# A change to a kernel

A Trainium2 kernel in raw Bass. Each change is traced through the code before it is run; then its result is given, and at the end why.

## The inputs

From the reference program:

~~~python
D_MODEL = 1024
BATCH = 1
SEQ = 512
DEPTH = 2
DEC_BATCH = 8
DEC_SEQ = 4
PAST_LEN = 1024
PAGE_SIZE = 128
N_BRANCH = 4
D_BR = D_MODEL // N_BRANCH
HEAD_DIM = 64
N_HEADS = D_BR // HEAD_DIM
CONV_W = 3
POOL_WINDOWS = (2, 4, 8, 16)
POOL_GROUP = D_BR // len(POOL_WINDOWS)
POOL_CTX = max(POOL_WINDOWS) - 1
RANK_W = D_MODEL // 16
RANK_A = D_MODEL // 16
RANK_G = D_MODEL // 8
D_CONV_IN = 3 * D_BR
D_RWKV_IN = 3 * D_BR + RANK_W + RANK_A + RANK_G
D_POOL_IN = D_BR
D_SB_IN = 3 * D_BR
D_IN = D_CONV_IN + D_RWKV_IN + D_POOL_IN + D_SB_IN
IN_SPLITS = (D_CONV_IN, D_CONV_IN + D_RWKV_IN, D_CONV_IN + D_RWKV_IN + D_POOL_IN)
RWKV_SPLITS = (D_BR, 2 * D_BR, 3 * D_BR, 3 * D_BR + RANK_W, 3 * D_BR + RANK_W + RANK_A)
D_FF = ((8 * D_MODEL // 3 + 127) // 128) * 128
N_MOD = 9
SB_BLOCK = 128
SB_BIAS_INIT = -8.0
EPS = 1e-6
LNX_EPS = 64e-5
kernel_name = 'hybrid_conv_rwkv7_pool_stickbreak_step'
~~~

The reference program's inputs, by name, type and shape:

~~~text
x_prompt: float32 [1, 512, 1024]
x_sample: float32 [8, 4, 1024]
c_prompt: float32 [1, 1024]
c_sample: float32 [8, 1024]
cache_k: float32 [2, 80, 128, 4, 64]
cache_v: float32 [2, 80, 128, 4, 64]
page_table: int32 [8, 8]
state_conv: float32 [2, 8, 2, 256]
state_shift: float32 [2, 8, 1024]
state_wkv: float32 [2, 8, 4, 64, 64]
state_pool: float32 [2, 8, 15, 256]
ada_w: float32 [2, 1024, 9216]
ada_b: float32 [2, 9216]
norm_g: float32 [2, 3, 1024]
w_ffn_up: float32 [2, 2, 1024, 5632]
w_ffn_down: float32 [2, 2, 2816, 1024]
w_in: float32 [2, 1024, 2816]
conv_w: float32 [2, 3, 256]
rwkv_mu: float32 [2, 1024]
rwkv_w0: float32 [2, 256]
rwkv_w2: float32 [2, 64, 256]
rwkv_a0: float32 [2, 256]
rwkv_a2: float32 [2, 64, 256]
rwkv_g2: float32 [2, 128, 256]
rwkv_k_k: float32 [2, 256]
rwkv_k_a: float32 [2, 256]
rwkv_r_k: float32 [2, 256]
rwkv_lnx_g: float32 [2, 256]
rwkv_lnx_b: float32 [2, 256]
pool_w: float32 [2, 4, 64, 64]
pool_scale: float32 [2, 256]
q_norm_g: float32 [2, 64]
k_norm_g: float32 [2, 64]
sb_bias: float32 [2, 4]
w_gate: float32 [2, 4, 1024, 1024]
w_branch: float32 [2, 4, 256, 1024]
w_out: float32 [2, 1024, 1024]
~~~

## The kernel

This version passes the check below. Parts that the changes do not touch are left out, as marked.

~~~python
from contextlib import ExitStack
import numpy as np
import concourse.bass as bass
from concourse import mybir
F32 = mybir.dt.float32
I32 = mybir.dt.int32
ALU = mybir.AluOpType
ACT = mybir.ActivationFunctionType
P = 128
D_MODEL, DEPTH = 1024, 2
KT = D_MODEL // P
TP, NSEQ, TD = 512, 8, 4
TS = NSEQ * TD
T = TP + TS
HALF = T // 2
# ... lines 16 to 95 left out
SPLIT = (2, 10)
PLAIN_FILLS = FILLS - 4 * (SPLIT[1] - SPLIT[0])
SPLIT_PE = {"B00": 1, "B11": 2, "B10": 3}
SPLIT_ACT = {n: i + 1 for i, n in enumerate(("first", "g11", "g22", "g21", "g12"))}
SPLIT_DVE = {n: i + 1 for i, n in enumerate(("U2", "U3", "m11", "c22", "c21", "m22", "c12", "m21", "m12"))}
def plain_fill(f):
    return f if f < 4 * SPLIT[0] else f - 4 * (SPLIT[1] - SPLIT[0])
# ... lines 103 to 115 left out
    before = [(a, b, c) for a in range(DEPTH) for b in range(2) for c in range(1, PAIRS + 1)
              if (a, b, c) < (l, f, r) and chunk_of(a, b, c) is not None]
# ... lines 118 to 121 left out
    before = [1 for a in range(DEPTH) for b in range(3) if (a, b) < (l, n) and norm_chunk(a, b) is not None]
# ... lines 123 to 146 left out
           ("gate", 24, 2 * FILLS), ("gate_b", 8, 8), ("out", 4, 4),
           ("up1", FT, FT), ("down1", DOWN, DOWN)] for l in range(DEPTH)]
UNIT0, UNITS = {}, 0
for _n, _k in (("up0", SINGLE), ("down0", DOWN), ("gate_b", 4), ("out", 4), ("up1", SINGLE), ("down1", DOWN)):
    UNIT0[_n] = UNITS
    UNITS += _k
LOAD0, PART0 = [{} for _ in range(DEPTH)], [{} for _ in range(DEPTH)]
LOADS = PARTS = 0
for _l in range(DEPTH):
    for _n, _k, _m in STAGES[_l]:
        LOAD0[_l][_n], PART0[_l][_n] = LOADS, PARTS
        LOADS, PARTS = LOADS + _k, PARTS + _m
TURNS_AT = {("in", 4): (0,), ("in", 8): (1, 2), ("in", 9): (3,), ("in", 10): (4,), ("gate", 0): (5,),
            ("gate", 1): (6,), ("gate", 2): (7,)}
def load_number(l, stage, i):
    return LOAD0[l][stage] + i
def unit_of(stage, i):
    return UNIT0[stage] + i
def in_half(n):
    j, c, hf = n // 4, n // 2 % 2, n % 2
    return (j, c, hf) if j else (j, hf, c)
def last_part(l, stage, n):
    if stage == "in":
        k = 4 * n + 4
    elif stage == "gate":
        k = n // 2 * 8 + 7 + n % 2
# ... lines 173 to 179 stand in the diff
    def upto(self, layer, n):
        return layer * (self.per_layer * self.unit) + (n * self.unit + self.credit)
def build(nc, xT, cT, cst_d, lp_d, pages_d, w_ada, w_up, w_down, w_in, w_gate, w_branch, w_out,
          cache_d, o_y, o_k, o_v, o_conv, o_shift, o_wkv, o_pool):
    ctx = ExitStack()
    with ctx:
        def sb(name, shape, dt=F32):
            return ctx.enter_context(nc.sbuf_tensor(name, shape, dt))
        def signal(name, per_layer, credit=0, unit=1):
            return Signal(ctx.enter_context(nc.semaphore(name)), per_layer, credit, unit)
        x = sb("x", [P, KT, T])
        u = sb("u", [P, KT, T])
        proj = sb("proj", [P, NIN, T])
        y = sb("y", [P, KT, T])
        ring = sb("ring", [P, R, PANEL])
        masked_room = sb("masked_room", [P, 16 * P])
        cst = sb("cst", [P, NCST])
        lp = sb("lp", [P, NLP])
        mod = sb("mod", [P, 72, 9])
        mod_a = sb("mod_a", [P, 24, 9])
        csil = sb("csil", [P, KT, 32])
        stage_out = sb("stage_out", [P, 2 * 18 + 8 * 9 + 2 * 9 * CTX])
        pages = sb("pages", [1, NSEQ * NPAGE], I32)
        ws = sb("ws", [P, 10760])
        hid, merged = proj, proj
        so_conv = stage_out[:, 0:36].rearrange("p (f n) -> p f n", f=2)
# ... lines 206 to 288 left out
        split_first, split_second = (masked_room[:, 1024 + HALF * i:1024 + HALF * i + HALF] for i in (1, 2))
        split_third, split_gate = sig_d[:, 0, :], sig_d[:, 1, :]
# ... lines 291 to 337 left out
        ps = ctx.enter_context(nc.psum_tensor("ps", [P, 8, 512], F32))
# ... lines 339 to 344 left out
                v = stage_out[:, 0:HALF] if i == 3 else rtail[:, HALF * i:HALF * i + HALF]
                return v.rearrange("p (k n) -> p k n", k=2)
            n = 3 * (t - 1) + (0, 1, None, 2)[i]
            v = proj[:, 20 + n // 2, HALF * (n % 2):HALF * (n % 2) + HALF] if n < 4 else \
                u[:, n - 4, HALF:T] if n < 8 else last_inner[:, :]
            return v.rearrange("p (k n) -> p k n", k=2)
        def hid_sum(c, i, k):
            if c == 0 and (i, k) == (3, 3):
                return rs[:, 0:HALF]
            return hid_sums[c][:, HID_ROOM[4 * i + k] if c == 0 else 4 * i + k, :]
        def gate_sum(i, k):
            return rs[:, 0:HALF] if (i, k) == (3, 3) else hid_sums[0][:, 4 * i + k, :]
        def out_sum(i, k):
            return hid_sums[2][:, 4 * (0, 2, 3, 1)[i] + k, :]
        def split_tok(i, k):
            if i < 2:
                return split_t12[:, i, k, :]
            if i == 2:
                return split_t3[:, k, :]
            return split_t4a[:, k, :] if k < 3 else split_t4b
        def split_sums(l, g):
            gate, room = (load_number(l, "gate", 2 * g + i) % R for i in range(2))
            a21 = ring[:, gate, 0:4 * 256].rearrange("p (k m) -> p k m", k=4)[:, :, P:256]
            s1, s2, s4 = (ring[:, room, 512 * i:512 * i + 512].rearrange("p (k m) -> p k m", k=4) for i in (1, 2, 3))
            return s1, s2, a21, s4
        def split_act(engine, l, g, name):
# ... lines 371 to 376 stand in the diff
            engine.wait_ge(part.sem, part.upto(0, PART0[l]["gate"] + 8 * g + k))
        def seven_bank(d, p, j):
            return (7 * p + j + (7, 2, 7)[d]) % 8
        def pair_pe(engine, l, f, r, name):
            engine.wait_ge(pr_pe.sem, pr_pe.upto(l, (f * PAIRS + r - 1) * len(PAIR_PE) + PAIR_PE[name]))
        def pair_act(engine, l, f, r, name):
            engine.wait_ge(pr_act.sem, pr_act.upto(l, (f * PAIRS + r - 1) * len(PAIR_ACT) + PAIR_ACT[name]))
        def pair_dve(engine, l, f, r, name):
            engine.wait_ge(pr_dve.sem, pr_dve.upto(l, (f * PAIRS + r - 1) * len(PAIR_DVE) + PAIR_DVE[name]))
        def pair_sums(engine, l, f, r, name):
            engine.wait_ge(pr_pool.sem, pr_pool.upto(l, pair_pool(f, r, name)))
        def panel_wait(engine, l, stage, i):
            n = load_number(l, stage, i)
            engine.wait_ge(loaded[n % R].sem, loaded[n % R].upto(0, n // R + 1))
            return n % R
        def slot(h):
            return 2 * (h % 2) + h // 2
        def gate_bank(f):
            return 6 if f == 5 else 4
        def squares(k):
            return sq[:, 0, :] if k == 0 else sq[:, 1, :] if k % 2 else gt[:, 0, :]
        def pair(b):
            return ps[:, 2 * b:2 * b + 2, 0:HALF]
        def halves(v):
            return v.rearrange("p (a n) -> p a n", a=2)
# ... lines 402 to 406 left out
        def settled(bank=None):
            if bank is None:
                nc.vector.memset(pause_col(), 0.0)
            else:
                nc.tensor.matmul(ps[:, bank, 0:1], cst[:, ONES:ONES + P], cst[:, 0:1], start=True, stop=True)
# ... lines 412 to 449 left out
        sq_done = signal("squares", 24)
        sq_sum = signal("squares_added", 3 * 5)
        sum_done = signal("square_sums", 3)
        rt_done = signal("roots", 4)
        un_done = signal("normed", 32)
        up_done = signal("u_prompt", 32)
        us_done = signal("u_sample", 3)
        t_sums = signal("token_sums", 2 * 4)
        h_sums = signal("hidden_sums", 2 * 13)
        w_sums = signal("weight_sums", UNITS * 4)
        wi_pe = signal("block_products", UNITS * 7)
        dn_act = signal("seven_scalar", 3 * 4)
        dn_dve = signal("seven_vector", 3 * 4 * 7)
        g_sums = signal("gate_token_sums", 5)
        o_sums = signal("merged_sums", 4)
        branch_pe = signal("last_branch_products", 4)
        gb_act = signal("last_gate_scalar", 4 * 5)
        gb_dve = signal("last_gate_vector", 4 * 5)
        wi_act = signal("up_scalar", 2 * SINGLE * 3)
        wi_dve = signal("up_vector", 2 * SINGLE * 6)
        h_done = signal("hidden", 2 * FT, credit=2)
        x_done = signal("x_tiles", 24, credit=2)
        in_done = signal("proj_halves", 44)
        merge_done = signal("merged", 8)
        fill_gate = signal("half_gates", PLAIN_FILLS, credit=1)
        fill_sum = signal("half_merged", PLAIN_FILLS, credit=1)
# ... lines 476 to 481 stand in the diff
        kn_ready = signal("k_normed", 1)
        wkv_ready = signal("wkv_ready", 1)
        mix_done = signal("mix_done", 1, credit=1)
        pool_in = signal("pool_in", 1)
        pool_pe = signal("pool_products", 1)
        pool_out = signal("pool_out", 1)
        qk_sq = signal("qk_squares", 2)
        qk_sum = signal("qk_sums", 2)
        qk_ms = signal("qk_logs", 2)
        qk_rt = signal("qk_roots", 1)
        qk_turned = signal("qk_rows_exchanged", 4, unit=16)
        vt_pe = signal("v_turned", 1)
        vt_act = signal("v_tokens", 1)
        qp_done = signal("q_padded", 1)
        cache_used = signal("cache_used", 32 + 4, credit=4)
        at_pe = signal("att_products", 4 * 3)
        at_dve = signal("att_vector", 4 * 3)
        at_act = signal("att_scalar", 4 * 3)
        run_done = signal("key_block_sums", 4 * 2)
        se_pe = signal("sample_products", 4)
        se_dve = signal("sample_vector", 6)
        se_act = signal("sample_scalar", 3)
        RW_PE, RW_DVE, RW_ACT = 10 + 2 * 3 + 1, 8 + 2 * 2 + 1, 6 + 2
        rp_pe = signal("rwkv_pre_products", 4)
        rp_dve = signal("rwkv_pre_vector", 6)
        rp_act = signal("rwkv_pre_scalar", 8)
# ... lines 508 to 516 left out
        vec = signal("vector_chain", VEC_LINKS)
        act_own = signal("scalar_chain", ACT_LINKS)
        block = ctx.enter_context(nc.Block())
        def page_number(engine, n, pg):
            odd, hf, s = n // 8 % 2, n // 4 % 2, n % 4
            at_ = (2 * s + odd) * NPAGE + (NPAGE - 1 - (4 * hf + pg))
            return engine.value_load(pages[0:1, at_:at_ + 1], min_val=0, max_val=NPHYS - 1)
# ... lines 524 to 629 left out
        def _(pool):
            pool.dma_start(pages[:, :], pages_d).then_inc(pages_loaded.sem, 16)
            pool.wait_ge(pages_loaded.sem, 16)
            for l in range(DEPTH):
# ... lines 634 to 641 left out
                def block_sums(stage, place, unit, n):
# ... lines 643 to 651 left out
                    nc.gpsimd.tensor_tensor(sums[:, 0], a21, a22, ALU.add).then_inc(w_sums.sem, 1)
# ... lines 653 to 661 left out
                def first_pair_sums(f, r):
                    for a, (a11, a12, a21, a22) in enumerate(pair_blocks(f, r)):
                        nc.gpsimd.tensor_tensor(pair_s1[:, a], a21, a22, ALU.add).then_inc(pr_pool.sem, 1)
                def inner_sums(f, r, name, to, top, low):
                    nc.gpsimd.tensor_tensor(to[0], low[:, 0:2], low[:, 2:4], ALU.add).then_inc(pr_pool.sem, 1)
# ... lines 667 to 753 left out
                    pool.wait_ge(sp_sums.sem, sp_sums.upto(l, 2))
                    nc.gpsimd.tensor_tensor(split_t4a, b21[:, 0:3], split_t12[:, 1, 0:3], ALU.subtract).then_inc(sp_sums.sem, 1)
                    nc.gpsimd.tensor_tensor(split_t4b, b21[:, 3], split_t12[:, 1, 3], ALU.subtract).then_inc(sp_sums.sem, 1)
                    pool.wait_ge(rp_pe.sem, rp_pe.upto(l, 2))
                    pool.wait_ge(rp_dve.sem, rp_dve.upto(l, 1))
                    nc.gpsimd.tensor_tensor(split_t3, b22, b12, ALU.subtract).then_inc(sp_sums.sem, 1)
                def split_weight_sums(g):
                    s = panel_wait(pool, l, "gate", 2 * g)
                    panel_wait(pool, l, "gate", 2 * g + 1)
                    w = ring[:, s, :].rearrange("p (k m) -> p k m", k=KT)
                    a11, a12, a21, a22 = w[:, 0:4, 0:P], w[:, 4:8, 0:P], w[:, 0:4, P:256], w[:, 4:8, P:256]
                    s1, s2, s3, s4 = split_sums(l, g)
                    done = 4 * (g - SPLIT[0])
                    nc.gpsimd.tensor_tensor(s1, a21, a22, ALU.add).then_inc(sp_weights.sem, 1)
                    pool.wait_ge(sp_weights.sem, sp_weights.upto(l, done + 1))
                    nc.gpsimd.tensor_tensor(s2, s1, a11, ALU.subtract).then_inc(sp_weights.sem, 1)
                    nc.gpsimd.tensor_tensor(s3, a11, a21, ALU.subtract).then_inc(sp_weights.sem, 1)
                    pool.wait_ge(sp_weights.sem, sp_weights.upto(l, done + 2))
                    nc.gpsimd.tensor_tensor(s4, a12, s2, ALU.subtract).then_inc(sp_weights.sem, 1)
                weight_sums(0)
                pool.wait_ge(x_done.sem, x_done.upto(l, 8))
                cache_loads(0, 4)
                for to, at, ready in ((k_turned, P_K, kn_ready), (q_turned, P_Q, qp_done)):
                    pool.wait_ge(ready.sem, ready.upto(l, 1))
                    for a in (0, HD):
                        pool.dma_start(to[a:a + HD, :, :], proj[HD - a:P - a, at:at + 2, 0:TP])\
# ... lines 780 to 787 stand in the diff
                for p in range(4):
                    block_sums("out", p, unit_of("out", p), 4)
                weight_sums(1)
        @block.tensor
        def _(pe_):
            def mm(out, lhsT, rhs, start=True, stop=True, skip=False):
                return nc.tensor.matmul(out, lhsT, rhs, start=start, stop=stop, skip_group_check=skip)
            def cmat(at, n=P, rows=P):
                return cst[0:rows, at:at + n]
            def tile(b, w, c0, rhs, k0=0, nk=KT, ks=256, first=True, last=True):
                for k in range(nk):
                    for hf in range(2):
                        m = mm(ps[:, 2 * b + hf, 0:HALF], w[:, k * ks + c0:k * ks + c0 + P],
                               rhs[:, k0 + k, hf * HALF:hf * HALF + HALF],
                               start=first and k == 0, stop=last and k == nk - 1)
                return m
            def keep_clock(n, bank):
                for _ in range(n):
                    mm(ps[:, bank, 0:MASKS], cmat(ONES), cst[:, 0:MASKS])
            def panel(l, stage, i):
                return panel_wait(pe_, l, stage, i)
            def sum_squares(l, n):
                if n:
                    pe_.wait_ge(dn_act.sem, dn_act.upto(l, 4 * n))
                elif l:
                    pe_.wait_ge(dn_act.sem, dn_act.upto(l, 0))
                for step, k in enumerate((0, 6, 7)):
# ... lines 815 to 818 left out
                    for hf in range(2):
                        m = mm(ps[:, SUM_BANK[n] + hf, 0:HALF], cmat(ONES), squares(k)[:, hf * HALF:hf * HALF + HALF],
# ... lines 821 to 824 left out
            def modulation(l, w, n, done, bank=6):
# ... lines 826 to 828 left out
                for kk in range(2):
                    for j in range(4):
                        m = mm(ps[32 * j:32 * j + 32, bank, 0:256], csil[:, 2 * kp + kk, :],
# ... lines 832 to 854 left out
            def ffn(l, f):
# ... lines 856 to 873 left out
                def pair(r):
                    rooms = [load_number(l, f"up{f}", 2 * r + a) % R for a in range(2)]
                    def plain(bank, w, v, first, done):
                        for k in range(4):
                            m = mm(ps[:, bank, 0:HALF], w(k), v(k), start=first and k == 0, stop=k == 3, skip=True)
# ... lines 879 to 883 left out
                    def inner(bank, at, w, v, first=True):
                        for k in range(2):
                            m = mm(ps[:, bank, QUARTER * at:QUARTER * at + QUARTER], w(k), v(k),
# ... lines 887 to 965 left out
                def product(bank, w, v, first, frees=False, u0=None):
                    for k in range(4):
                        if u0 is not None:
                            wait_u(l, 2 * f, u0 + k + 1)
                        m = mm(ps[:, bank, 0:HALF], w(k), v(k), start=first and k == 0, stop=k == 3, skip=True)
# ... lines 971 to 1092 left out
            def last_gates(l, fill):
                def product(bank, w, v, first, frees=False):
                    for k in range(4):
                        m = mm(ps[:, bank, 0:HALF], w(k), v(k), start=first and k == 0, stop=k == 3, skip=True)
# ... lines 1097 to 1144 left out
            for l in range(DEPTH):
# ... lines 1146 to 1150 left out
                def halves_in(a, b):
                    for n in range(a, b):
                        j, c, hf = in_half(n)
# ... lines 1154 to 1160 left out
                        for k in range(KT):
                            if n == 0:
                                wait_u(l, 1, k + 1)
                            m = mm(ps[:, 4 + n % 2, 0:HALF], ring[:, load_number(l, "in", j) % R,
                                                                       k * 256 + c * P:k * 256 + c * P + P],
                                   u[:, k, hf * HALF:hf * HALF + HALF], start=k == 0, stop=k == KT - 1)
# ... lines 1167 to 1191 left out
                def fill(f, a=0, b=10):
                    g, c, hf = f // 4, f // 2 % 2, f % 2
                    slots = [load_number(l, "gate", 2 * g + i) % R for i in range(2)]
                    cols = slice(hf * HALF, hf * HALF + HALF)
                    for j in range(a, b):
                        gate = j < KT
                        if j in (0, KT) and f % 4 == 0:
                            panel(l, "gate", 2 * g + j // KT)
                        if j == 0:
                            if f == 4 * SPLIT[1]:
                                split_act(pe_, l, SPLIT[1] - 1, "g11")
                            pe_.wait_ge(fill_gate.sem, fill_gate.upto(l, plain_fill(f) - (f == 5)))
                        if j == KT:
                            if f == 4 * SPLIT[1]:
                                split_dve(pe_, l, SPLIT[1] - 1, "m12")
                            pe_.wait_ge(fill_sum.sem, fill_sum.upto(l, plain_fill(f)))
                        k = j if gate else j - KT
                        m = mm(ps[:, gate_bank(f) if gate else 5, 0:HALF],
                               ring[:, slots[not gate], k * 256 + c * P:k * 256 + c * P + P],
                               (u if gate else y)[:, k if gate else BRANCH_ROWS[f // 16] + k, cols],
                               start=k == 0, stop=j in (KT - 1, KT + 1))
                        if j in (KT - 1, KT + 1):
# ... lines 1214 to 1217 left out
                def split_fill(g, n):
                    gate, branch = (load_number(l, "gate", 2 * g + i) % R for i in range(2))
                    s1, s2, s3, s4 = split_sums(l, g)
                    ready = 4 * (g - SPLIT[0])
                    first = g == SPLIT[0]
# ... lines 1223 to 1230 left out
                    def product(bank, w, v, start):
                        for k in range(4):
                            m = mm(ps[:, bank, 0:HALF], w(k), v(k), start=start and k == 0, stop=k == 3, skip=True)
                        m.then_inc(part.sem, 1)
                    def branch_half(bank, c, hf):
                        for k in range(2):
                            m = mm(ps[:, bank, 0:HALF], ring[:, branch, k * 256 + c * P:k * 256 + c * P + P],
                                   y[:, BRANCH_ROWS[g // 4] + k, hf * HALF:hf * HALF + HALF], start=k == 0, stop=k == 1)
                        return m
                    if n == 0:
                        panel(l, "gate", 2 * g)
                        if first:
                            pe_.wait_ge(fill_gate.sem, fill_gate.upto(l, 4 * SPLIT[0]))
# ... lines 1244 to 1246 left out
                    elif n == 1:
                        pe_.wait_ge(sp_weights.sem, sp_weights.upto(l, ready + 2))
                        pe_.wait_ge(sp_sums.sem, sp_sums.upto(l, 2))
                        if not first:
                            split_dve(pe_, l, g - 1, "m21")
# ... lines 1252 to 1255 left out
                    elif n == 3:
                        pe_.wait_ge(sp_weights.sem, sp_weights.upto(l, ready + 3))
                        pe_.wait_ge(sp_sums.sem, sp_sums.upto(l, 5))
                        split_dve(pe_, l, g, "U2")
                        product(6, weights(s3), sums(2), False)
                        panel(l, "gate", 2 * g + 1)
                        if first:
                            pe_.wait_ge(fill_sum.sem, fill_sum.upto(l, 4 * SPLIT[0]))
                        else:
                            split_dve(pe_, l, g - 1, "m12")
                        branch_half(5, 0, 0).then_inc(sp_branch.sem, 1)
                    elif n == 4:
                        if not first:
                            split_dve(pe_, l, g - 1, "c12")
                        product(7, weights(s1), sums(0), True)
                    elif n == 5:
                        split_dve(pe_, l, g, "U3")
                        product(6, raw(4, P), sums(3), False)
                        split_dve(pe_, l, g, "m11")
                        branch_half(5, 1, 1).then_inc(sp_branch.sem, 1)
                    elif n == 6:
                        pe_.wait_ge(sp_weights.sem, sp_weights.upto(l, ready + 4))
                        split_dve(pe_, l, g, "c22")
                        product(7, weights(s4), tok(4, HALF), False)
                    else:
                        split_dve(pe_, l, g, "c21")
                        branch_half(6, 1, 0).then_inc(sp_branch.sem, 1)
                        split_dve(pe_, l, g, "m22")
# ... lines 1284 to 1299 left out
                def cache_scores(turn):
                    odd, hf = turn // 2, turn % 2
                    for j in range(4):
                        pe_.wait_ge(cache_loaded[j].sem, cache_loaded[j].upto(l, 4 * (turn + 1)))
                    for f2 in range(2):
                        for j in range(4):
                            m = mm(ps[group(j), 6 + hf, :], qs[:, 2 * odd + f2, group(j)],
# ... lines 1307 to 1315 left out
                def cache_values(turn):
                    odd, hf = turn // 2, turn % 2
                    for j in range(4):
                        pe_.wait_ge(cache_loaded[j].sem, cache_loaded[j].upto(l, 16 + 4 * (turn + 1)))
                    for pg in range(4):
                        for j in range(4):
                            m = mm(ps[group(j), 6, odd * 256:odd * 256 + 256], keyT[:, 4 * hf + pg, group(j)],
# ... lines 1323 to 1393 left out
                def low_rank(b, rows, ft):
                    for hf in range(2):
                        c = slice(hf * HALF, hf * HALF + HALF)
                        m = mm(ps[:, 2 * b + hf, 0:HALF], lp[rows, W2A2 + ft * P:W2A2 + ft * P + P], xt2[rows, 0, c])
# ... lines 1398 to 1456 left out
                for tt in range(NTT):
                    def piece(k):
                        split_fill(SPLIT[0] + 2 * tt + k // 8, k % 8)
# ... lines 1460 to 1467 left out
                    for bank, at, v in ((2, 0, Bp), (2, 2 * P, Kp), (3, 0, stmp)):
                        for c in range(2):
                            m = nc.tensor.transpose(ps[:, bank, at + c * P:at + c * P + P], v[:, c, :], cmat(IDENT))
# ... lines 1471 to 1570 left out
                split_dve(pe_, l, SPLIT[1] - 1, "c12")
# ... lines 1572 to 1628 left out
        def _(act):
            own = [0]
            def link(layer, ins):
                own[0] += 1
                ins.then_inc(act_own.sem, 1)
                act.wait_ge(act_own.sem, act_own.upto(layer, own[0]))
# ... lines 1635 to 1638 left out
            def copy_modulation(l, chunk, done, number, bank=6):
                act.wait_ge(done.sem, done.upto(0, number))
                act.wait_ge(mod_pe.sem, mod_pe.upto(l, chunk))
                f(turned_mod, ps[:, bank, 0:256], ACT.Copy).then_inc(mod_act.sem, 1)
# ... lines 1643 to 1665 left out
            def norm(l, n):
                if l == n == 0:
                    log_and_exp_tables()
                    for k in range(KT):
# ... lines 1670 to 1682 left out
                for i, (a, b) in enumerate(((0, HALF), (HALF, TP)) if n == 1 else ((0, TP),)):
                    for k in range(KT):
# ... lines 1685 to 1722 left out
            for l in range(DEPTH):
# ... lines 1724 to 1752 left out
                def split_gates(g, name, v):
                    split_dve(act, l, g, name)
# ... lines 1755 to 1801 left out
                    m = f(halves(bv[:, ft, :]), pair(ft), ACT.Sigmoid, bias=col(A0 + ft))
                m.then_inc(rp_act.sem, 1)
                f(halves(e1[:, 0, :]), pair(3), ACT.Sigmoid, bias=col(W0)).then_inc(rp_act.sem, 1)
                gates(2, 3)
                act.wait_ge(rp_pe.sem, rp_pe.upto(l, 2))
                f(halves(e1[:, 1, :]), pair(3), ACT.Sigmoid, bias=col(W0 + 1)).then_inc(rp_act.sem, 1)
                for ft in range(2):
                    m = f(halves(gg[:, ft, :]), pair(ft), ACT.Copy)
                m.then_inc(rp_act.sem, 1)
                gates(3, 4)
                log_and_exp_tables()
                act.wait_ge(rp_dve.sem, rp_dve.upto(l, 3))
                link(l, f(xt2[:, :, :], xt2[:, :, :], ACT.Ln))
                f(xt2[:, :, :], xt2[:, :, :], ACT.Exp, scale=-0.5).then_inc(rp_act.sem, 1)
                act.wait_ge(rp_dve.sem, rp_dve.upto(l, 5))
                f(e2, e2, ACT.Exp)
                f(e1, e3, ACT.Exp)
                f(e3, e3, ACT.Exp, scale=-1.0).then_inc(rp_act.sem, 1)
                gates(4, 8)
                for tt in range(NTT):
                    def tile_pe(n):
                        return rw_pe.upto(l, n + tt * RW_PE)
                    def by_chunks(v):
                        return v.rearrange("p (c g) n -> p c (g n)", c=2)
                    def first(i):
                        g = SPLIT[0] + 2 * tt + i
# ... lines 1828 to 1833 stand in the diff
                        split_part(act, l, g, 3)
                        if g == SPLIT[0]:
                            act.wait_ge(fill_sum.sem, fill_sum.upto(l, 4 * SPLIT[0]))
                        f(split_gate, ps[:, 4, 0:HALF], ACT.Sigmoid).then_inc(sp_act.sem, 1)
                    def copy_two():
                        f(by_chunks(MA), ps[:, 2:4, 0:P], ACT.Copy)
                        f(by_chunks(MB), ps[:, 2:4, P:2 * P], ACT.Copy).then_inc(rw_act.sem, 1)
                    g0 = SPLIT[0] + 2 * tt
                    act.wait_ge(rw_pe.sem, tile_pe(2))
                    f(turned, ps[:, 2, :], ACT.Copy)
                    f(vt, ps[:, 3, 0:256], ACT.Copy).then_inc(rw_act.sem, 1)
                    if tt:
                        split_gates(g0 - 1, "c12", split_second)
                    act.wait_ge(rw_pe.sem, tile_pe(3))
                    f(by_chunks(MD), ps[:, 2:4, 0:P], ACT.Copy).then_inc(rw_act.sem, 1)
                    first(0)
                    act.wait_ge(rw_pe.sem, tile_pe(4))
                    copy_two()
                    act.wait_ge(rw_pe.sem, tile_pe(5))
                    f(MC.rearrange("p h n -> p (h n)"), ps[:, 2, 0:2 * P], ACT.Copy).then_inc(rw_act.sem, 1)
                    gate11(0)
                    act.wait_ge(rw_pe.sem, tile_pe(7))
                    copy_two()
                    split_gates(g0, "c22", split_third)
                    act.wait_ge(rw_pe.sem, tile_pe(9))
                    copy_two()
                    split_gates(g0, "c21", split_first)
                    split_gates(g0, "c12", split_second)
                    act.wait_ge(rw_pe.sem, tile_pe(11))
                    f(r0[:, 0:P], ps[:, 0, 0:P], ACT.Copy).then_inc(rw_act.sem, 1)
                    first(1)
                    gate11(1)
                    act.wait_ge(rw_pe.sem, tile_pe(14))
                    f(r0[:, P:2 * P], ps[:, 0, 0:P], ACT.Copy).then_inc(rw_act.sem, 1)
                    split_gates(g0 + 1, "c22", split_third)
                    split_gates(g0 + 1, "c21", split_first)
                split_gates(SPLIT[1] - 1, "c12", split_second)
                act.wait_ge(rs_pe.sem, rs_pe.upto(l, 1))
                f(turned[0:TS, :], ps[0:TS, 2, :], ACT.Copy)
                f(vt[0:TS, :], ps[0:TS, 3, 0:256], ACT.Copy).then_inc(rs_act.sem, 1)
                gates(40, 41)
                act.wait_ge(rs_pe.sem, rs_pe.upto(l, 3))
                f(r0[0:TS, :], ps[0:TS, 2, 0:256], ACT.Copy).then_inc(rs_act.sem, 1)
                gates(41, 42)
                act.wait_ge(rs_pe.sem, rs_pe.upto(l, 4))
                f(sat[0:TS, :], ps[0:TS, 1, 0:256], ACT.Copy).then_inc(rs_act.sem, 1)
                gates(42, 45)
                act.wait_ge(wkv_ready.sem, wkv_ready.upto(l, 1))
                act.dma_start(o_wkv[l, :, :, 1:9, :], lp[:, SWKV:SWKV + 2 * NSEQ * HD].rearrange(
                    "p (f s i) -> p f s i", f=2, s=NSEQ)).then_inc(wkv_stored.sem, 16)
                for q in range(2):
                    rows = slice(HD * q, HD * q + HD)
                    act.dma_start(o_wkv[l, rows, :, 0, :], sbd[rows, :, rows])\
                        .then_inc(wkv_stored.sem, 16)
                gates(45, 46)
                log_and_exp_tables()
                act.wait_ge(gn_pe.sem, gn_pe.upto(l, 2))
                for ft in range(2):
                    m = f(halves(e2[:, ft, :]), pair(ft), ACT.Ln, scale=1.0 / HD, bias=cst[:, BIAS + 2:BIAS + 3])
                link(l, m)
                f(e2, e2, ACT.Exp, scale=-0.5).then_inc(gn_act.sem, 1)
                gates(46, 48)
                for p in range(4):
                    unit = unit_of("gate_b", p)
                    act.wait_ge(wi_pe.sem, wi_pe.upto(l, 7 * unit + 1))
                    if p:
                        act.wait_ge(gb_dve.sem, gb_dve.upto(l, 5 * (p - 1) + 4))
                    else:
                        act.wait_ge(mix_done.sem, mix_done.upto(l, 1))
# ... lines 1903 to 1913 left out
                assert own[0] == ACT_LINKS, ("ACT_LINKS", own[0])
        @block.vector
        def _(dve):
            V = nc.vector
            own = [0]
            def link(layer, ins):
                own[0] = own[0] + 1
                ins.then_inc(vec.sem, 1)
                dve.wait_ge(vec.sem, vec.upto(layer, own[0]))
            def tt_(out, a, b, op):
                return V.tensor_tensor(out, a, b, op)
# ... lines 1925 to 1928 left out
            MUL, ADD, SUB, MAX = ALU.mult, ALU.add, ALU.subtract, ALU.max
# ... lines 1930 to 1934 left out
            def norm(l, n):
# ... lines 1936 to 1938 left out
                for i, (a, b) in enumerate(((0, HALF), (HALF, T)) if n == 1 else ((0, T),)):
                    dve.wait_ge(rt_done.sem, rt_done.upto(l, (1, 2, 4)[n] + i))
                    for k in range(KT):
# ... lines 1942 to 1948 left out
                def by_seq(v):
                    return v.unsqueeze(3).to_broadcast([P, KT, NSEQ, TD])
# ... lines 1951 to 1984 left out
            def seven(l, d):
                gate, chunks = (16, 40, 64)[d], len(SEVEN_CHUNKS[d])
                squares_next = d < 2 or l + 1 < DEPTH
                def add_prompt(m, hf, v):
                    a, b = hf * HALF, HALF if hf == 0 else TP
# ... lines 1990 to 1994 left out
                for p in range(4):
# ... lines 1996 to 1998 left out
                    def bank(j):
# ... lines 2000 to 2007 left out
                    tt_(second_out, first_out, bank(1), ADD).then_inc(dn_dve.sem, 1)
                    products(3)
                    tt_(third_out, first_out, bank(2), ADD).then_inc(dn_dve.sem, 1)
# ... lines 2011 to 2014 left out
                    tt_(fourth_out, third_out, bank(3), ADD).then_inc(dn_dve.sem, 1)
                    products(5)
                    drained(3)
                    tt_(second_out, fourth_out, bank(4), ADD).then_inc(dn_dve.sem, 1)
# ... lines 2019 to 2021 left out
                    tt_(third_out, third_out, bank(5), ADD).then_inc(dn_dve.sem, 1)
                    tt_(fourth_out, fourth_out, bank(5), ADD).then_inc(dn_dve.sem, 1)
# ... lines 2024 to 2027 left out
                    tt_(third_out, third_out, bank(6), ADD).then_inc(dn_dve.sem, 1)
# ... lines 2029 to 2050 left out
            def ffn(l, n):
# ... lines 2052 to 2060 left out
                def pair(r):
                    def blocks(v, a, b):
                        return v[:, QUARTER * a:QUARTER * b].rearrange("p (b n) -> p b n", n=QUARTER)
                    def got(bank, a, b):
                        return ps[:, bank, QUARTER * a:QUARTER * b]
# ... lines 2066 to 2228 left out
                dve.wait_ge(qk_rt.sem, qk_rt.upto(l, 1))
                k, q = proj[:, P_K:P_K + 2, :], proj[:, P_Q:P_Q + 2, :]
                stt(k, k, col(KN), sqk[:, 2:4, :], MUL, MUL).then_inc(kn_ready.sem, 1)
                link(l, stt(q, q, col(QN), sqk[:, 0:2, :], MUL, MUL))
                qv = qs[:, :, :].rearrange("p (o f) (j d g a t) -> p o f j d g a t", o=2, j=4, d=2, g=2, a=2)
                qt = q[:, :, TP:T].rearrange("p f (j o t) -> p o f j t", o=2, t=TD)
                for a in range(2):
                    r = slice(64 * a, 64 * a + 64)
                    for odd in range(2):
                        for f2 in range(2):
                            m = V.tensor_copy(qv[r, odd, f2, :, odd, f2, a, :], qt[r, odd, f2, :, :])
                m.then_inc(qp_done.sem, 1)
            def bank_run(b):
                return ps[:, b:b + 3, :].rearrange("p b n -> p (b n)")[:, 0:NZ]
            def fill_merge(l, f):
                dst = merged[:, f // 2 % KT, f % 2 * HALF:f % 2 * HALF + HALF]
                dve.wait_ge(part.sem, part.upto(0, PART0[l]["gate"] + 2 * f + 2))
                dve.wait_ge(fill_gate.sem, fill_gate.upto(l, plain_fill(f) + 1))
                o = dst if f < 16 else prod_d
                ins = tt_(o, sig_d[:, f % 2, :], ps[:, 5, 0:HALF], MUL)
                if f >= 16:
                    link(l, ins)
                    ins = tt_(dst, dst, prod_d, ADD)
                ins.then_inc(fill_sum.sem, 1)
            def split_add(l, g, name, out, a, bank, k):
                split_part(dve, l, g, k)
# ... lines 2255 to 2268 stand in the diff
                split_add(l, g, "U3", split_third, split_first, 6, 4)
            def split_merge_11(l, g):
                split_act(dve, l, g, "g11")
                split_branch(dve, l, g, "B00")
                split_merge(l, g, split_gate, 5, 0, 0)
            def split_sum_22(l, g):
                split_dve(dve, l, g, "U3")
                split_add(l, g, "c22", split_third, split_third, 7, 5)
            def split_sum_21(l, g):
                split_add(l, g, "c21", split_first, split_first, 6, 6)
            def split_merge_22(l, g):
                split_act(dve, l, g, "g22")
                split_branch(dve, l, g, "B11")
                split_merge(l, g, split_third, 5, 1, 1)
            def split_sum_12(l, g):
                split_dve(dve, l, g, "U2")
                split_add(l, g, "c12", split_second, split_second, 7, 7)
            def split_last_merges(l, g):
                split_act(dve, l, g, "g21")
                split_branch(dve, l, g, "B10")
                split_merge(l, g, split_first, 6, 1, 0)
                split_act(dve, l, g, "g12")
                split_part(dve, l, g, 8)
                split_merge(l, g, split_second, 5, 0, 1)
            def merges(l, a, b):
                for n in range(a, b):
                    fill_merge(l, n)
            def evict(l, a, b):
                for n in range(a, b):
                    j, c, hf = in_half(n)
                    dve.wait_ge(part.sem, part.upto(0, PART0[l]["in"] + n + 1))
                    V.tensor_copy(proj[:, 2 * IN_ORDER[j] + c, hf * HALF:hf * HALF + HALF], ps[:, 4 + n % 2, 0:HALF])\
# ... lines 2301 to 2468 left out
            def rwkv_tiles(l):
                for tt in range(NTT):
                    def tile_pe(n):
                        dve.wait_ge(rw_pe.sem, rw_pe.upto(l, n + tt * RW_PE))
                    g0 = SPLIT[0] + 2 * tt
# ... lines 2474 to 2543 left out
                            split_second_sum(l, g0 + 1)
                        else:
                            split_sum_22(l, g0 + 1)
                        tile_pe(13 + 3 * ch)
                        for q in range(2):
                            r = slice(64 * q, 64 * q + 64)
                            m = tt_(sbd[r, :, r], stmp[r, :, r], ps[r, 0:2, P:P + HD], ADD)
                        m.then_inc(rw_dve.sem, 1)
                        dve.wait_ge(rw_dve.sem, rw_dve.upto(l, 10 + 2 * ch + tt * RW_DVE))
                    split_sum_21(l, g0 + 1)
                    split_merge_22(l, g0 + 1)
                    tile_pe(17)
                    V.tensor_copy(yb[:, :, c], ps[:, 2:4, 0:P]).then_inc(rw_dve.sem, 1)
                    if tt + 1 < NTT:
                        states_ahead(tt + 1)
                    split_sum_12(l, g0 + 1)
            def rwkv_sample(l):
                def small(v):
                    return v[0:TS, :, 0:TS]
                def sbank(b):
                    return ps[0:TS, b, 0:P].rearrange("p (h n) -> p h n", h=NH)
                def masked(o, n, at):
                    got = ps[0:TS, 0:2, n * 2 * TS:n * 2 * TS + 2 * TS].rearrange("p q (f n) -> p q f n", f=2)
                    mask = cst[0:TS, at:at + TS].unsqueeze(1).unsqueeze(1).to_broadcast([TS, 2, 2, TS])
                    return tt_(small(o).rearrange("p (q f) n -> p q f n", q=2), got, mask, MUL)
                ends = e1[:, :, TP:T].rearrange("p f (s t) -> p f s t", s=NSEQ)[:, :, :, TD - 1]
# ... lines 2570 to 2575 stand in the diff
                tt_(small(ME), small(MA), across(cst[0:TS, IDENT:IDENT + TS], NH), ADD)
                masked(LakT, 2, S4U)
                masked(MrbT, 3, LE4)
                masked(MrkT, 4, LE4).then_inc(rs_dve.sem, 1)
                dve.wait_ge(rs_pe.sem, rs_pe.upto(l, 2))
                V.tensor_copy(small(MD), sbank(0))
                V.tensor_copy(stmp[:, :, 0:TS], ps[:, 7, 0:2 * TS].rearrange("p (f n) -> p f n", f=2))\
                    .then_inc(rs_dve.sem, 1)
                merges(l, 40, 41)
                dve.wait_ge(rs_pe.sem, rs_pe.upto(l, 3))
                tt_(small(MF), small(ME), sbank(0), ADD).then_inc(rs_dve.sem, 1)
                merges(l, 41, 42)
                dve.wait_ge(rs_act.sem, rs_act.upto(l, 3))
                seqm = over(cst[0:TS, SEQM:SEQM + NSEQ], 256)
                tt_(sam[0:TS], across(sat[0:TS, :], NSEQ), seqm, MUL).then_inc(rs_dve.sem, 1)
                dve.wait_ge(rs_pe.sem, rs_pe.upto(l, 5))
                V.tensor_copy(yb[:, :, TP:T], ps[:, 7, 2 * TS:4 * TS].rearrange("p (f n) -> p f n", f=2))
                dve.wait_ge(rs_pe.sem, rs_pe.upto(l, 6))
                tt_(sam[0:TS], across(vt[0:TS, :], NSEQ), seqm, MUL).then_inc(rs_dve.sem, 1)
                st = lp[:, SWKV:SWKV + 2 * NSEQ * HD].rearrange("p (f s i) -> p f s i", f=2, s=NSEQ)
                link(l, tt_(st, st, pends.unsqueeze(3).to_broadcast([P, 2, NSEQ, HD]), MUL))
                merges(l, 42, 44)
                dve.wait_ge(rs_pe.sem, rs_pe.upto(l, 7))
                tt_(st, st, ps[:, 2:4, :].rearrange("p f (s i) -> p f s i", s=NSEQ), ADD)\
                    .then_inc(wkv_ready.sem, 1)
            def gate_sums(l, i):
# ... lines 2602 to 2616 left out
            def last_gates(l):
                def out_sums(i):
                    return hid_sums[2][:, 4 * (0, 2, 3, 1)[i]:4 * (0, 2, 3, 1)[i] + 4, :]
                m11, m12, m21, m22 = (merged[:, 0:4, 0:HALF], merged[:, 0:4, HALF:T], merged[:, 4:8, 0:HALF],
                                      merged[:, 4:8, HALF:T])
                for p in range(4):
# ... lines 2623 to 2642 left out
                    for q in range(2):
                        m = merged[:, 2 * p + q, :]
# ... lines 2645 to 2651 left out
                    if p == 1:
                        dve.wait_ge(merge_done.sem, merge_done.upto(l, 4))
                        tt_(out_sums(0), m12, m11, SUB).then_inc(o_sums.sem, 1)
                dve.wait_ge(merge_done.sem, merge_done.upto(l, 8))
                dve.wait_ge(o_sums.sem, o_sums.upto(l, 1))
                tt_(out_sums(1), m22, out_sums(0), SUB).then_inc(o_sums.sem, 1)
                tt_(out_sums(2), m22, m12, SUB).then_inc(o_sums.sem, 1)
                dve.wait_ge(o_sums.sem, o_sums.upto(l, 2))
                tt_(out_sums(3), m21, out_sums(1), SUB).then_inc(o_sums.sem, 1)
# ... lines 2661 to 2685 left out
            for l in range(DEPTH):
# ... lines 2687 to 2710 left out
                assert own[0] == VEC_LINKS, ("VEC_LINKS", own[0])
def kernel(**a):
# ... lines 2713 to 2741 left out
    def panels(w, n):
        return c(w.reshape(L, KT, P, n, 256).transpose(0, 3, 2, 1, 4).reshape(L * n, P, PANEL))
    ada = a["ada_w"].reshape(L, CHUNK, 2, P, 9, D_MODEL).transpose(0, 4, 1, 3, 2, 5)
    up = a["w_ffn_up"].reshape(L, 2, KT, P, 2, FT, P).transpose(0, 1, 5, 3, 2, 4, 6)
# ... lines 2746 to 2750 left out
    gate = a["w_gate"][:, order].reshape(L, 4, KT, P, 4, 256).transpose(0, 1, 4, 3, 2, 5)
# ... lines 2752 to 2754 left out
    arrays = {
        "xT": c(feat(tokens)), "cT": c(np.concatenate([feat(cond), np.zeros((P, KT, 32 - 9), np.float32)], 2)), "constants": constants(), "params": c(np.stack(packs)),
# ... lines 2757 to 2762 left out
    outs = {"o_y": (P, KT, T), "o_k": (L, P, 2, T), "o_v": (L, P, 2, T), "o_conv": (L, P, 2, 18),
            "o_shift": (L, P, 8, 9), "o_wkv": (L, P, 2, 9, HD), "o_pool": (L, P, 2, 9 * CTX)}
    nc = bacc.Bacc("TRN2", target_bir_lowering=False, num_devices=1)
    ins = [nc.dram_tensor(k, v.shape, mybir.dt.from_np(v.dtype), kind="ExternalInput").ap()
           for k, v in arrays.items()]
    outp = [nc.dram_tensor(k, s, F32, kind="ExternalOutput").ap() for k, s in outs.items()]
    build(nc, *ins, *outp)
# ... lines 2770 to 2786 left out
~~~

## The check

Each version is built for the chip and then run in the instruction-level simulator with its race detector on. The run must end, and the outputs must be finite and agree with the reference within bounds. A version can fail by a data race, a semaphore race, a deadlock, NaN or inf, wrong values, a read of memory that it has not written, or a refusal by the build. The simulator fills memory that was never written with NaN and refuses most reads of bytes that still belong to an earlier tile.

## Change 1, to the kernel above

~~~diff
--- before.py
+++ after.py
@@ -173,7 +173,7 @@
     else:
         k = n + 1
     return PART0[l][stage] + k
-VEC_LINKS, ACT_LINKS, RW_LINKS = 146, 15, 5
+VEC_LINKS, ACT_LINKS, RW_LINKS = 122, 15, 5
 class Signal:
     def __init__(self, sem, per_layer, credit=0, unit=1):
         self.sem, self.per_layer, self.credit, self.unit = sem, per_layer, credit, unit
@@ -371,6 +371,9 @@
             engine.wait_ge(sp_act.sem, sp_act.upto(l, (g - SPLIT[0]) * len(SPLIT_ACT) + SPLIT_ACT[name]))
         def split_dve(engine, l, g, name):
             engine.wait_ge(sp_dve.sem, sp_dve.upto(l, (g - SPLIT[0]) * len(SPLIT_DVE) + SPLIT_DVE[name]))
+        def split_added(engine, l, g, k):
+            if g >= 4:
+                engine.wait_ge(sp_added.sem, sp_added.upto(l, 4 * (g - 4) + k))
         def split_branch(engine, l, g, name):
             engine.wait_ge(sp_branch.sem, sp_branch.upto(l, (g - SPLIT[0]) * len(SPLIT_PE) + SPLIT_PE[name]))
         def split_part(engine, l, g, k):
@@ -476,6 +479,7 @@
         sp_sums = signal("split_token_sums", 5)
         sp_weights = signal("split_weight_sums", 4 * (SPLIT[1] - SPLIT[0]))
         sp_branch = signal("split_branch_products", len(SPLIT_PE) * (SPLIT[1] - SPLIT[0]))
+        sp_added = signal("split_gates_added", 4 * (SPLIT[1] - 4))
         sp_act = signal("split_scalar", len(SPLIT_ACT) * (SPLIT[1] - SPLIT[0]))
         sp_dve = signal("split_vector", len(SPLIT_DVE) * (SPLIT[1] - SPLIT[0]))
         so_ready = signal("states_staged", 3)
@@ -780,8 +784,16 @@
                             .then_inc(qk_turned.sem, 16)
                 cache_loads(4, 32)
                 split_token_sums()
+                split_weight_sums(SPLIT[0])
                 for g in range(*SPLIT):
-                    split_weight_sums(g)
+                    if g + 1 < SPLIT[1]:
+                        split_weight_sums(g + 1)
+                    if g >= 4:
+                        for name, v, c, hf in (("m11", split_gate, 0, 0), ("m22", split_third, 1, 1),
+                                               ("m21", split_first, 1, 0), ("m12", split_second, 0, 1)):
+                            dst = merged[:, (2 * g + c) % KT, hf * HALF:hf * HALF + HALF]
+                            split_dve(pool, l, g, name)
+                            nc.gpsimd.tensor_tensor(dst, dst, v, ALU.add).then_inc(sp_added.sem, 1)
                 pool.wait_ge(gn_dve.sem, gn_dve.upto(l, 1))
                 for p in range(4):
                     block_sums("gate_b", 2 * p, unit_of("gate_b", p), 4)
@@ -1828,6 +1840,7 @@
                         split_part(act, l, g, 1)
                         if g > SPLIT[0]:
                             split_dve(act, l, g - 1, "m21")
+                            split_added(act, l, g - 1, 3)
                         f(split_first, ps[:, 4, 0:HALF], ACT.Copy).then_inc(sp_act.sem, 1)
                     def gate11(i):
                         g = SPLIT[0] + 2 * tt + i
@@ -2255,14 +2268,11 @@
                 tt_(out, a, ps[:, bank, 0:HALF], ADD).then_inc(sp_dve.sem, 1)
             def split_merge(l, g, v, bank, c, hf):
                 dst = merged[:, (2 * g + c) % KT, hf * HALF:hf * HALF + HALF]
-                ins = tt_(v if g >= 4 else dst, v, ps[:, bank, 0:HALF], MUL)
-                if g >= 4:
-                    link(l, ins)
-                    ins = tt_(dst, dst, v, ADD)
-                ins.then_inc(sp_dve.sem, 1)
+                tt_(v if g >= 4 else dst, v, ps[:, bank, 0:HALF], MUL).then_inc(sp_dve.sem, 1)
             def split_second_sum(l, g):
                 if g > SPLIT[0]:
                     split_dve(dve, l, g - 1, "m12")
+                    split_added(dve, l, g - 1, 4)
                 split_act(dve, l, g, "first")
                 split_add(l, g, "U2", split_second, split_first, 6, 2)
             def split_third_sum(l, g):
@@ -2570,6 +2580,7 @@
                 scaled_states(slice(TP, T), TS, (pends, ends))
                 scaled_keys(l, slice(TP, T), TS, ends, NSEQ).then_inc(rs_dve.sem, 1)
                 split_last_merges(l, SPLIT[1] - 1)
+                split_added(dve, l, SPLIT[1] - 1, 4)
                 dve.wait_ge(rs_pe.sem, rs_pe.upto(l, 1))
                 link(l, masked(MA, 0, S4U))
                 masked(MB, 1, S4L)
~~~

### Trace

1. The hunks in order.
- `VEC_LINKS` goes from 146 to 122.
- New helper `split_added` waits on `sp_added` for g >= 4 only.
- New semaphore `sp_added` has 4*(10-4) = 24 counts per layer.
- Pool computes weight sums one group ahead. For g = 4..9 it runs four in-place adds into `merged`, reading `split_gate`, `split_third`, `split_first`, `split_second`.
- ACT `first` gains a wait for add 3 of g-1.
- DVE `split_merge` keeps the multiply from PSUM and drops the link and the add.
- `split_second_sum` gains a wait for add 4 of g-1.
- `rwkv_sample` gains a wait for add 4 of g = 9 after `split_last_merges`.

2. Counts. The removed link ran for g = 4..9, four merges each, so 24 links, and 146-24 = 122. Pool makes 6*4 = 24 increments per layer, numbered `4 * (g - 4) + k`: g = 4 gives 1..4, g = 6 gives 9..12, g = 9 gives 21..24. Layer 1 adds 24. Only Pool increments the semaphore, so no other increment can meet a wait.

3. Legality. The adds take `merged` (an alias of `proj`), `sig_d` and `masked_room`. PSUM stays with the DVE multiply, `tt_(v if g >= 4 else dst, v, ps[:, bank, 0:HALF], MUL)`. The Trainium skill's PSUM page bars GpSimd from PSUM, and no Pool operand is there. Each operand is 272 fp32 wide, so the shapes agree.

4. Does Pool read a product before it exists? It waits `split_dve(pool, l, g, name)` for m11, m22, m21, m12, numbers 3, 6, 8, 9. Each increment sits on the multiply that wrote v. The value order is right, and this wait replaces the removed link.

5. The accumulator `merged`. For g = 4, rows 8%8 = 0 and 1 were first written by DVE fills 0..3, ahead of m11 of g = 4 on that queue, with many instructions between. For g = 6, rows 4 and 5 follow the direct merges of g = 2. For g = 8, rows 0 and 1 return; Pool's wait on m11 of g = 8 follows DVE's waits for add 4 of g = 4 and later groups. Fill 40 uses row 20%8 = 4, last added by g = 6, and DVE's wait in `rwkv_sample` precedes `merges(l, 40, 41)`. These accesses are ordered.

6. Can the lookahead deadlock? At g = 2 Pool has weights 2 and computes 3. At g = 4 it computes 5, then waits for m11 of 4, whose weights came one trip earlier. Weights 6 wait for m12 of g = 4. That needs PE part 8 of g = 4 and DVE's `split_last_merges`, neither needing weights 6. At g = 9 no lookahead is made. PE finishing g needs U2 of g, hence add 4 of g-1, which Pool made before asking for the panels of g+1. The frees in the loader are left out, but no printed wait points back to a later Pool instruction.

7. `split_first`, middle trip g = 6. ACT overwrites it in `first` after `split_added(act, l, g - 1, 3)`. Value 3 is reached after the adds of m11, m22 and m21, so Pool has finished reading `split_first` of g = 5.

8. `split_gate`, g = 6. ACT writes it in `gate11`, after `first` of the same group on the same queue. The wait at 3 includes add 1, so the write is covered.

9. `split_second` and `split_third`. U2 writes the second after `split_added(dve, l, g - 1, 4)`. U3 writes the third and follows U2 by its number in `SPLIT_DVE`. Inside the groups the reuse is guarded.

10. What overwrites these buffers after g = 9? The line `split_third, split_gate = sig_d[:, 0, :], sig_d[:, 1, :]` makes them the plain fills' gate buffers. `fill_merge` reads `sig_d[:, f % 2, :]`, so ACT's `gates(40, 41)` writes `sig_d[:, 0]`, the bytes of `split_third`. No `first` follows g = 9, so ACT has no further `split_added`.

11. Old order at that place: ACT runs `split_gates(SPLIT[1] - 1, "c12", split_second)`, which waits for DVE number 7. m22 is number 6 and included its read of `split_third` for the add, so the old write was safe. Now number 6 means only that the multiply finished; Pool reads `split_third` afterwards, and number 7 says nothing about Pool's adds of g = 9.

12. Does another printed wait cover it? ACT then waits for `rs_pe` 1. The natural feeder, `rs_dve` 1 from `scaled_keys(...)`, is issued before `split_last_merges` and before DVE's new wait. The following `rs_dve` increment, on `masked(MrkT, ...)`, comes after the new wait, but DVE issues it only after it too has waited for `rs_pe` 1. So `rs_pe` 1 cannot carry the DVE wait for add 24 through that increment.

13. PE side of fill 40. Its gate products wait for g11 of g = 9 and `fill_gate` up to plain fill 8. Its wait on m12 stands only at `j == KT`, after the gate products. Even m12 is a DVE multiply, not Pool's add. `fill_sum` counts plain DVE merges, not Pool adds. The ordering could still exist if PE placed fill 40 after its wait on the second `rs_dve` increment. PE lines 1572 to 1628 and the body of `gates` are left out. The explicit g11 and m12 waits inside fill 40 suggest that it begins earlier, since the later `rs_dve` value would already imply them.

14. Fill 41 writes `sig_d[:, 1]`, the old `split_gate`. ACT first waits for `rs_pe` 3, and DVE's order before that stage passes through its add-24 wait. That reuse is much better covered than fill 40's. DVE's masked work is behind its own new wait.

15. Weighing. Counts, shapes, accumulator order and reuse between groups hold. The weak access is ACT's fill 40 gate write to `sig_d[:, 0]` against Pool's m22 add of g = 9 reading `split_third`. The c12 wait that used to order it no longer covers the reader, and no printed line replaces it. A race is possible even if Pool usually finishes in time, and a race detector should report it. The unseen position of fill 40 on PE leaves real room for a pass; a data race is the forecast.

Verdict before the run: it fails with a data race (chance of passing: 42 in 100).

### Result

The version failed with a data race.

~~~text
RaceCondition: Single-core race (core 0)
WRITE(ws) without proper synchronization with prior op READ(ws) which is Pool instruction #445, but this WRITE is only synchronized with Pool instructions through #443.
Prior Instruction I-4391 :  PL TensorTensor wait:S[split_vector]>=69 out=[dt.float32@proj_set+1904:[[11968, 128], [1, 272]]] in=[dt.float32@proj_set+1904:[[11968, 128], [1, 272]], dt.float32@ws_set+3264:[[10760, 128], [1, 272]]] op=AluOpType.add  update:S[split_gates_added]++1
Current Instruction I-20482 : ACT Activation wait:S[part_done]>=160 out=[dt.float32@ws_set+3264:[[10760, 128], [1, 272]]] in=[dt.float32@ps_set+2048:[[4096, 128], [1, 272]], 0, 1, 0] func=ActivationFunctionType.Sigmoid  update:S[half_gates]++1
~~~

## Trying a fix

Step 11 found it: `split_vector` 69 is 7*9+6, m22 of g = 9, so Pool #445 still reads `split_third` when ACT's `gates(40, 41)` writes `ws_set+3264`. ACT needs Pool's second add there; waiting for it also covers the first add, hence `split_gate` in fill 41.

~~~diff
--- before.py
+++ after.py
@@ -1885,4 +1885,5 @@
                 f(turned[0:TS, :], ps[0:TS, 2, :], ACT.Copy)
                 f(vt[0:TS, :], ps[0:TS, 3, 0:256], ACT.Copy).then_inc(rs_act.sem, 1)
+                split_added(act, l, SPLIT[1] - 1, 2)
                 gates(40, 41)
                 act.wait_ge(rs_pe.sem, rs_pe.upto(l, 3))
~~~

The wait asks for 22 counts of `sp_added` per layer, and Pool makes 24, so it can be met. Counts 21 and 22 need m11 and m22 of g = 9, whose ACT inputs are issued earlier on that queue; no cycle appears in the printed lines. Link totals stay unchanged. DVE's wait for count 24 guards `split_first` and `split_second` there. The remaining risk is a second race in left-out users of `merged` or `masked_room`; a pass is likely. Chance of passing: 85 in 100.

The patched version passed the check.

The pass confirms that ACT's missing order after Pool's m22 add was the fault; the patched version was not run on a chip. The body of `gates` is left out, so naming it as the writer rested partly on inference, which the pass supports. The patch cures the fault and keeps the adds on Pool. It gives up only the freedom of ACT's fill 40 to begin before that add. No other printed place needs mending.

## Why change 1 failed

A wait on a semaphore orders a later write only after the instructions that its count covers and those already ordered before them. Before the change, m22's `sp_dve` increment sat on the add, the last reader of `split_third`, so ACT's wait for c12 of g = 9, number 7, covered that read too.

The rule comes from the code. The Trainium skill's architecture overview adds that engines run in parallel and meet only through semaphores, so a chip could add a gate in place of a product (not run).

The trace in hindsight. The forecast was right, and by the real cause. Steps 10 and 11 decided it, and they hold.

Steps 12 and 13 rested partly on left-out PE lines and on a guess that fill 40 begins early. The message settles that doubt: no ordering from Pool's m22 add reached ACT. Step 14's partly open reuse of `split_gate` by fill 41 is closed in the patched version by the same wait, since Pool's first add comes before its second. Step 6's left-out loader caused no reported deadlock, and the patched version completed the check.

To carry over. When a read moves to another engine while the old semaphore stays on the producer, list every later writer of the read buffer, including aliases used after the loop ends, and check that each is ordered after the new reader, by its own wait or through another engine that has waited for it.
